# A change to a kernel

A Trainium2 kernel in Tile for eight cores. Each change is traced through the code before it is run; then its result is given, and at the end why.

## The inputs

From the reference program:

~~~python
D_MODEL = 1024
BATCH = 1
SEQ = 512
DEPTH = 1
N_META = 16
D_FF = 2816
EPS = 1e-6
FOURIER_GROUPS = 8
FOURIER_GROUP_DIM = 64
D_FOURIER = FOURIER_GROUPS * FOURIER_GROUP_DIM
D_SCONV = 512
SCONV_WIDTH = 3
DN_HEADS = 4
DN_HEAD_DIM = 128
D_DN = DN_HEADS * DN_HEAD_DIM
DN_CONV_WIDTH = 3
CHUNK = 64
N_BRANCH = 3
PROJ_SIZES = (D_FOURIER, 3 * D_SCONV, 3 * D_DN, D_DN, 2 * DN_HEADS, 2 * DN_HEADS, N_BRANCH * D_MODEL)
D_IN_PROJ = D_FOURIER + 3 * D_SCONV + 3 * D_DN + D_DN + 4 * DN_HEADS + N_BRANCH * D_MODEL
kernel_name = "hybrid_fourier_shortconv_gdn_encoder"
_drawn_inputs = setup_float32
def setup_float32(seed: int = 0) -> dict:
    key = jax.random.key(0)
    ks = jax.random.split(key, 20)
    f32 = jnp.float32
    def dense(k, shape, fan_in):
        return jax.random.normal(k, shape, f32) * fan_in ** -0.5
    x = jax.random.normal(ks[0], (BATCH, SEQ, D_MODEL), f32)
    meta_tokens = jax.random.normal(ks[1], (N_META, D_MODEL), f32)
    norm_gains = 1.0 + 0.05 * jax.random.normal(ks[2], (DEPTH, 6, D_MODEL), f32)
    ffn1_wi = dense(ks[3], (DEPTH, D_MODEL, 2 * D_FF), D_MODEL)
    ffn1_wo = dense(ks[4], (DEPTH, D_FF, D_MODEL), D_FF)
    ffn2_wi = dense(ks[5], (DEPTH, D_MODEL, 2 * D_FF), D_MODEL)
    ffn2_wo = dense(ks[6], (DEPTH, D_FF, D_MODEL), D_FF)
    w_in = dense(ks[7], (DEPTH, D_MODEL, D_IN_PROJ), D_MODEL)
    sconv_w = dense(ks[8], (DEPTH, SCONV_WIDTH, D_SCONV), SCONV_WIDTH)
    dn_conv_w = dense(ks[9], (DEPTH, DN_CONV_WIDTH, 3 * D_DN), DN_CONV_WIDTH)
    dn_A_log = jnp.log(jax.random.uniform(ks[10], (DEPTH, 2, DN_HEADS), f32, 1.0, 16.0))
    dt = jnp.exp(jax.random.uniform(ks[11], (DEPTH, 2, DN_HEADS), f32,
                                    math.log(1e-3), math.log(1e-1)))
    dn_dt_bias = dt + jnp.log(-jnp.expm1(-dt))
    dn_norm = 1.0 + 0.05 * jax.random.normal(ks[12], (DEPTH, DN_HEAD_DIM), f32)
    w_fourier = dense(ks[13], (DEPTH, D_FOURIER, D_MODEL), D_FOURIER)
    w_sconv_out = dense(ks[14], (DEPTH, D_SCONV, D_MODEL), D_SCONV)
    w_dn_out = dense(ks[15], (DEPTH, D_DN, D_MODEL), D_DN)
    w_out = dense(ks[16], (DEPTH, D_MODEL, D_MODEL), D_MODEL)
    return {"x": x, "meta_tokens": meta_tokens, "norm_gains": norm_gains,
            "ffn1_wi": ffn1_wi, "ffn1_wo": ffn1_wo, "ffn2_wi": ffn2_wi, "ffn2_wo": ffn2_wo,
            "w_in": w_in, "sconv_w": sconv_w, "dn_conv_w": dn_conv_w, "dn_A_log": dn_A_log,
            "dn_dt_bias": dn_dt_bias, "dn_norm": dn_norm, "w_fourier": w_fourier,
            "w_sconv_out": w_sconv_out, "w_dn_out": w_dn_out, "w_out": w_out}
def setup_float32(seed=0):
    import zlib
    import numpy as np
    out = dict(_drawn_inputs(seed))
    spreads = {}
    factors = {'dn_norm': 3.975}
    for name, (base, spread) in spreads.items():
        noise = np.random.default_rng([zlib.crc32(name.encode()), seed]).standard_normal(out[name].shape)
        drawn = base * np.exp(spread * noise) if base else spread * noise
        out[name] = __import__('jax').numpy.asarray(drawn.astype(out[name].dtype))
    for name, factor in factors.items():
        out[name] = (out[name] * factor).astype(out[name].dtype)
    return out
def setup_inputs():
    return {k: jnp.asarray(v).astype(jnp.bfloat16) for k, v in setup_float32(0).items()}
~~~

## The kernel

This version passes the check below. Parts that the changes do not touch are left out, as marked.

~~~python
import numpy as np
import ml_dtypes
import concourse.bass as bass
from concourse import mybir
BF = mybir.dt.bfloat16
F32 = mybir.dt.float32
ALU = mybir.AluOpType
ACT = mybir.ActivationFunctionType
G = [list(range(8))]
EPS = 1e-6
C = 88
NCH = 6
T = 528
# ... lines 14 to 16 left out
def _consts():
    cb = np.zeros((128, 128 + 128 + 8 * C + 128 + C), np.float32)
# ... lines 19 to 27 left out
    cb[0:C, 256 + 7 * C:256 + 8 * C] = np.where(c <= s, 0.0, -1e30)
    f = np.arange(64)
    ang = 2 * np.pi * ((f[:, None] * f[None, :]) % 64) / 64
    o = 256 + 8 * C
    cb[0:64, o:o + 64] = np.cos(ang) / 8
# ... lines 33 to 41 stand in the diff
    pm = np.zeros((128, 256), np.float32)
    p = np.arange(128)
    pm[:, 0:128] = (p[:, None] % 64) == (p[None, :] % 64)
    pm[:, 128:256] = np.eye(128)
    pc = np.zeros((8, 128, 8), np.float32)
# ... lines 47 to 54 left out
def kernel(tc, ins, outs):
# ... lines 56 to 58 left out
    dft_d = nc.inline_tensor(dft_np, name="kdft")
    cf_d = nc.inline_tensor(cf_np, name="kcf")
    pc_d = nc.inline_tensor(pc_np, name="kpc")
# ... lines 62 to 65 left out
    with tc.sbuf_pool(name="w", bufs=1) as wp:
        def load(shape, src, name, dtype=BF, eng=None):
# ... lines 68 to 70 left out
        def gate(dma, after):
            if after is not None:
                tc.add_manual_dep(dma.ins, after.ins.name, mybir.DependencyInfo(mybir.DependencyClass.Sync, mybir.DependencyReason.DATA), reason="dma order")
        tab = {"cur": None, "acts": []}
        def nosync(ins_, on):
            tc.add_manual_dep(ins_, on, mybir.DependencyInfo(mybir.DependencyClass.NoSync, mybir.DependencyReason.SCHED_ONLY), reason="table order")
        def table(name):
            p = nc.scalar.preload_act_table_set(name)
            if tab["cur"] is not None:
                nosync(p.ins, tab["cur"])
            for a_ in tab["acts"]:
                nosync(p.ins, a_)
            tab["cur"], tab["acts"] = p.ins.name, []
            return p
        def act_(**kw):
            i_ = nc.scalar.activation(**kw)
            if kw["func"] in (ACT.Ln, ACT.Exp, ACT.Silu, ACT.Tanh):
                nosync(i_.ins, tab["cur"])
                tab["acts"].append(i_.ins.name)
            return i_
        wz = wp.tile([128, 512], BF, name="wz")
        nc.vector.memset(wz[:], 0.0)
        def warm(dst, n, rhs=None, after=None):
            rhs = wz[:] if rhs is None else rhs
            for _ in range(n):
                m_ = nc.tensor.matmul(dst[:, 0:rhs.shape[-1]], lhsT=wz[:, 0:128], rhs=rhs, start=True, stop=True)
                if after is not None:
                    nosync(m_.ins, after)
                after = m_.ins.name
            return after
        LNEXP, EXPTANH, SILU = "natural_log_exp_and_others", "exp_and_others", "silu_and_others"
# ... lines 102 to 113 left out
        ident = ci[:, 0:128]
        ones = ci[:, 128:256]
        def load_wi(w, nm, after=None):
# ... lines 117 to 123 left out
        def load_wo(w, nm, after=None):
# ... lines 125 to 132 left out
        pc = load([128, 8], pc_d[bass.ds(pid, 1), :, :].rearrange("o p f -> (o p) f"), "pc", F32)
        for j in range(3):
            src = ins["dn_conv_w"][0].rearrange("t (j c) -> t j c", j=3)
# ... lines 136 to 146 left out
        cf = load([C, C + 128], cf_d[:, :], "cf", F32)
        cb = wp.tile([128, cb_np.shape[1]], BF, name="cb")
        nc.sync.dma_start(out=cb[:, 256:], in_=cb_d[:, 256:])
        wm = wp.tile([128, 8, 9 * 128], BF, name="wm")
        nc.gpsimd.memset(wm[:, :, 16:64], 0.0)
        wr = ins["w_in"][0].rearrange("(k p) f -> p k f", p=128)
        cols = [(0, 16, 4096), (64, 64, 3584 + zoff)]
# ... lines 154 to 172 stand in the diff
                            (wout[:, 0:4], ins["w_out"][0, 0:512].rearrange("(k p) d -> p k d", p=128)),
                            (wout[:, 4:8], ins["w_out"][0, 512:1024].rearrange("(k p) d -> p k d", p=128))):
                gate(nc.sync.dma_start(out=t_, in_=src), after)
        gcol = wp.tile([128, 48], F32, name="gcol")
        gc2 = wp.tile([128, 16], F32, name="gc2")
# ... lines 178 to 184 left out
        snp = [wp.tile([128, 16 * 66], BF, name=f"snp{i}") for i in range(4)]
        rcp = [wp.tile([128, 16 * 66], BF, name=f"rcp{i}") for i in range(4)]
# ... lines 187 to 190 left out
        def bank(ps, tag, dtype=F32):
            return ps.tile([128, 512 if dtype == F32 else 1024], dtype, name=tag + ("b" if dtype == BF else ""), tag=tag)
        rrow = wp.tile([128, 8, 66], BF, name="rrow")
        p0s = tc.psum_pool(name="psf1", bufs=6)
        ps = p0s.__enter__()
        psx_ = tc.psum_pool(name="psx1", bufs=1)
        px1 = psx_.__enter__()
        with tc.sbuf_pool(name="s0", bufs=2) as sp:
# ... lines 199 to 206 left out
            for i in range(5):
                src = xt[i]
# ... lines 209 to 247 left out
        def ffn(ps, wa, wb, wo, W, rrow, order, pre, mid, consume):
            H = 4 * W
            with tc.sbuf_pool(name="sf", bufs=2) as sp, tc.collective(replica_groups=G, shared_outs=[t[:] for t in rcp], sems=4) as cc:
# ... lines 251 to 279 left out
                for i, d in enumerate(order):
                    e = i // 2
                    py = [ps.tile([128, 512], F32, name="py", tag="pp") for _ in range(2)]
# ... lines 283 to 290 left out
                    if i % 2 == 1:
                        inc = cc.remote_dma_broadcast_einops(
                            rcp[e][:, 0:16 * W].rearrange("p (r d t) -> p r d t", d=2, t=W), snd,
                            remote_sem=cc.sems[e], rearrange="R p d S t -> S p R d t")
                for e in range(4):
                    cc.wait_inc(cc.sems[e], inc, acquire=[rcp[e][:]])
# ... lines 297 to 307 left out
        def norm_pair(ps, sp, piece, tags, W, gi, gn, mul, sq_scale):
# ... lines 309 to 335 left out
            def finish(pw):
# ... lines 337 to 342 left out
                r_, a_, r2_ = r[:, 0:W], a[:, 0:W], r2[:, 0:W]
# ... lines 344 to 367 left out
                with tc.collective(replica_groups=G, shared_outs=[t_[:] for t_ in hgt], sems=2) as cc:
                    for i in range(2):
                        inc = cc.remote_dma_broadcast_einops(hgt[i][:, 0:32 * W].rearrange("p (r f) -> p r f", r=8), hnp[i][:, 0:4 * W], remote_sem=cc.sems[i], repeat="R p f -> S p R f")
                    for i in range(2):
                        cc.wait_inc(cc.sems[i], inc, acquire=[hgt[i][:]])
# ... lines 373 to 379 stand in the diff
        def mid1():
            pt2 = px1.tile([128, 16], BF, name="pt2", tag="x0")
            nc.tensor.transpose(pt2[:], stg2[:], ident[0:16, 0:16])
            nc.vector.tensor_copy(gc2[:], pt2[:])
            po = px1.tile([128, 8, 66], BF, name="po", tag="x1")
            for d in range(8):
                nc.tensor.transpose(po[:, d, :], xown[:, 128 * d:128 * (d + 1)], ident[0:66, 0:66])
            nc.vector.tensor_copy(h_own[:], po[:])
            prep_h(px1, sp1, "x0", 66, 2)
        def piece1(e):
# ... lines 390 to 395 stand in the diff
        def consume1(e):
# ... lines 397 to 402 stand in the diff
        gv = gc2[:, 0:9].rearrange("p (j o) -> p j o", o=3)
# ... lines 404 to 414 stand in the diff
        psx_.__exit__(None, None, None)
        p0s.__exit__(None, None, None)
        sn1.__exit__(None, None, None)
        xpool.__exit__(None, None, None)
        gas = [snp[1 + b_][:, 0:512].rearrange("p (a t) -> p a t", a=8) for b_ in range(3)]
        gar = [rcp[1 + b_][:, 0:512].rearrange("p (a t) -> p a t", a=8) for b_ in range(3)]
        yz, yzr = [t_[:, 0:1024].rearrange("p (s b t) -> p s b t", s=8, t=64) for t_ in (snp[0], rcp[0])]
        zsn = wp.tile([128, 8, 64], BF, name="zsn")
        zrc = wp.tile([128, 8, 64], BF, name="zrc")
# ... lines 424 to 426 left out
        NM = [(0, 128), (128, 128), (256, 128), (384, 128), (512, 16)]
        U = slice(64, 128)
        def s3(ap):
            return ap.rearrange("p (s t) -> p s t", t=64)
        def w4(ap):
            return ap.rearrange("p (s t) -> p s t", s=4)
        def vw(p, n=66):
            return p[:, 0:4 * n].rearrange("p (s t) -> p s t", t=n)
        def cc_(t, n):
            return t[:, C * n:C * n + C]
        def ch(t, n):
            return t[n // 3][:, (n % 3) * C:(n % 3) * C + C]
# ... lines 439 to 444 left out
        idC = ident[0:C, 0:C]
        with tc.sbuf_pool(name="sm", bufs=1) as sp, tc.psum_pool(name="psm", bufs=1) as ps, tc.manual_schedule(engines={mybir.EngineType.PE}):
            mm_ = nc.tensor.matmul
            def pptile(dtype=F32):
                return ps.tile([128, 512 if dtype == F32 else 1024], dtype, name="pp" if dtype == F32 else "ppb", tag="pp", bufs=4)
# ... lines 450 to 461 stand in the diff
                while key not in V and fq:
                    fill(0.01)
            def g_proj(col, done, n=66):
                pp = [pptile(), pptile()]
                for k_ in range(8):
                    for hh in range(2):
                        m = mm_(pp[hh][:, 0:4 * n], lhsT=wm[:, k_, col:col + 128], rhs=H4(k_ // 4, 66)[:, 4 * hh:4 * hh + 4, k_ % 4, 0:n], start=(k_ == 0), stop=(k_ == 7))
                        if not first_mm:
                            first_mm.append(m)
                        yield 0.14
                done(pp)
# ... lines 473 to 475 left out
            def seq(fns, out, pp, rows=slice(0, 128)):
                for hh in range(2):
                    v = vw(pp[hh])[rows]
                    fns[hh](out=w4(out[:, 16 + 256 * hh:272 + 256 * hh]), in_=v[:, :, 0:64])
                    fns[hh](out=w4(out[:, 8 * hh:8 * hh + 8]), in_=v[:, :, 64:66])
            def xs_tile(j):
                xs = sp.tile([128, T + 2], BF, name=f"xs{j}")
                nc.gpsimd.memset(xs[:, 0:1], 0.0)
                nc.gpsimd.memset(xs[:, T + 1:T + 2], 0.0)
                return xs
# ... lines 486 to 492 stand in the diff
                xs = V["xs", j]
                sv = sp.tile([128, T], BF, name=f"sv{j}")
                for hh in range(2):
# ... lines 496 to 507 stand in the diff
                V["sv", j] = sv
            def g_ssq(j, nm, eng):
                sv = V["sv", j]
                sq = sp.tile([128, T], BF, name="sqq", bufs=2)
# ... lines 512 to 531 left out
            def ab_done(pp):
                V["ab"] = pp
            run(g_proj(0, ab_done))
            late_loads(first_mm[0])
# ... lines 536 to 542 stand in the diff
                nc.vector.tensor_copy(w4(abf[0:16, 16 + 256 * hh:272 + 256 * hh]), f_[:, :, 0:64])
                nc.vector.tensor_copy(w4(abf[0:16, 8 * hh:8 * hh + 8]), f_[:, :, 64:66])
                nc.scalar.copy(out=w4(abf[32:48, 256 * hh:256 * hh + 256]), in_=r_[:, ::-1, 63::-1])
                nc.scalar.copy(out=w4(abf[32:48, 512 + 8 * hh:520 + 8 * hh]), in_=r_[:, ::-1, 65:63:-1])
# ... lines 547 to 549 left out
            def k_done(pp):
                xs = xs_tile(1)
                tmp = sp.tile([128, T], BF, name="tmp")
                tm2 = sp.tile([128, T], BF, name="tm2")
                for hh in range(2):
                    f_, r_ = vw(pp[hh]), vw(pp[1 - hh])
                    for o_, i_ in ((tmp[:, 16 + 256 * hh:272 + 256 * hh], f_[:, :, 0:64]), (tmp[:, 8 * hh:8 * hh + 8], f_[:, :, 64:66])):
                        nc.scalar.activation(out=w4(o_), in_=i_, func=ACT.Copy, scale=ff)
                    for o_, i_ in ((tm2[:, 256 * hh:256 * hh + 256], r_[:, ::-1, 63::-1]), (tm2[:, 512 + 8 * hh:520 + 8 * hh], r_[:, ::-1, 65:63:-1])):
                        nc.vector.tensor_scalar(out=w4(o_), in0=i_, scalar1=fb, scalar2=None, op0=ALU.mult)
                nc.vector.tensor_tensor(out=xs[:, 1:T + 1], in0=tmp[:], in1=tm2[:], op=ALU.add)
                V["xs", 1] = xs
# ... lines 562 to 568 stand in the diff
            nc.vector.tensor_copy(adf[:, 1:2], adt[:, 1:2])
            act_(out=adf[:, 0:1], in_=adt[:, 0:1], func=ACT.Exp)
            xa = sp.tile([C, NCH], F32, name="xa")
            nc.vector.tensor_scalar(out=xa[:], in0=plc[:, :, 1], scalar1=adf[:, 1:2], scalar2=None, op0=ALU.add)
# ... lines 573 to 576 left out
            beta = sp.tile([C, NCH], F32, name="beta")
            act_(out=beta[:], in_=plc[:, :, 0], func=ACT.Exp, scale=-1.0)
            table(EXPTANH)
            gg = sp.tile([C, NCH], F32, name="gg")
# ... lines 581 to 591 left out
            gc = sp.tile([128, 2, NCH], F32, name="gc")
# ... lines 593 to 598 left out
            ET = sp.tile([C, NCH, C], F32, name="ET")
# ... lines 600 to 614 left out
            rk2 = sp.tile([C, NCH], F32, name="rk2")
# ... lines 616 to 618 left out
            AT = sp.tile([C, NCH, C], BF, name="AT")
# ... lines 620 to 622 left out
            Tt = [None, None]
            with tc.high_priority(2000):
                for hh in range(2):
                    q_ = slice(3 * hh, 3 * hh + 3)
# ... lines 627 to 629 left out
                    Tt[hh] = sp.tile([C, 3, C], BF, name=f"Tt{hh}", bufs=2)
                    nc.vector.tensor_tensor(out=Tt[hh][:], in0=AT[:, q_], in1=msk(0), op=ALU.mult)
            kbv = sp.tile([C, NCH, 256], BF, name="kbv")
            kd = sp.tile([C, NCH, 128], BF, name="kd")
            pk = bank(ps, "r0", BF)
            for n in range(NCH):
                nc.tensor.transpose(pk[0:C, 128 * n:128 * n + 128], cc_(k, n), ident)
            kt = sp.tile([C, NCH, 128], BF, name="kt")
            nc.scalar.copy(out=kt[:].rearrange("p a b -> p (a b)"), in_=pk[0:C, 0:768])
            egl = sp.tile([128, NCH], F32, name="egl")
# ... lines 640 to 646 stand in the diff
            def bcol(t):
# ... lines 648 to 654 stand in the diff
            nc.gpsimd.tensor_tensor(out=kd[:], in0=kt[:], in1=bcol(kds), op=ALU.mult)
            egr = sp.tile([128, T], BF, name="egr")
            rqr = sp.tile([128, T], BF, name="rqr")
# ... lines 658 to 672 stand in the diff
                rq = rnorm(V["vv", "q"], "q")
                nc.vector.tensor_scalar(out=rqb[:], in0=rq[:], scalar1=128.0 ** -0.5, scalar2=None, op0=ALU.mult)
                q = V["sv", 0]
                nc.gpsimd.tensor_tensor(out=qd[:], in0=q[:], in1=egr[:], op=ALU.mult)
                pat = [pptile(), pptile()]
                for n in range(NCH):
# ... lines 679 to 685 stand in the diff
                for n in range(NCH):
                    nc.tensor.transpose(pkv[0:C, 128 * n:128 * n + 128], cc_(v, n), ident)
# ... lines 688 to 696 stand in the diff
                prq = [pptile(), pptile()]
                for n in range(NCH):
                    mm_(ch(prq, n), lhsT=rqb[:, n:n + 1].to_broadcast([C, 128]), rhs=idC, start=True, stop=True)
                    yield 0.07
# ... lines 701 to 703 left out
            def b_done(pp):
# ... lines 705 to 708 left out
            def c_done(pp):
                hs = sp.tile([128, T], BF, name="hs", tag="tmp")
                seq((nc.scalar.copy, nc.scalar.copy), hs[U], pp, U)
                for hh in range(2):
                    vC = vw(pp[hh])[0:64]
# ... lines 714 to 728 stand in the diff
                V["cc"].wait_inc(V["cc"].sems[i_], 16, acquire=[t_[:]])
            def g_s():
                pyS = pptile()
                for o2 in range(3):
                    mm_(pyS[:], lhsT=dg[U, 9 + o2, :], rhs=chh[U, 16 + o2:528 + o2], start=(o2 == 0), stop=(o2 == 2))
                    yield 0.27
                for u in range(2):
                    q_ = slice(64 * u, 64 * u + 64)
# ... lines 737 to 756 stand in the diff
                sq = sp.tile([128, 8, 66], BF, name="sqh")
                nc.scalar.activation(out=sq[:, :, 0:64], in_=h_own[:, :, 0:64], func=ACT.Square)
                pr = pptile()
                for d in range(8):
                    mm_(pr[:, 0:64], lhsT=ones, rhs=sq[:, d, 0:64], start=(d == 0), stop=(d == 7))
                    yield 0.05
                nc.scalar.copy(out=sh[:, 0:64], in_=pr[:, 0:64])
                nc.gpsimd.tensor_tensor(out=hgp[:, :, 0:64], in0=h_own[:, :, 0:64], in1=gain(4).unsqueeze(2).to_broadcast([128, 8, 64]), op=ALU.mult)
            class late:
                def __init__(self, f):
                    self.f, self.g = f, None
# ... lines 768 to 774 stand in the diff
            for j in range(7):
                pxs, Xs, Tn = [None, None], [None, None], [None, None]
                with tc.high_priority(2000):
# ... lines 778 to 786 left out
                with tc.high_priority(2000):
                    for hh in range(2):
# ... lines 789 to 794 left out
                        if j > 0:
# ... lines 796 to 800 left out
                            Tt[hh] = Tn[hh]
                fill(0.42)
            wu = sp.tile([C, NCH, 256], BF, name="wu")
            GT = sp.tile([128, NCH, C], BF, name="GT", tag="AT")
            nA = sp.tile([128, NCH, 128], BF, name="nA")
# ... lines 806 to 884 stand in the diff
                act_(out=rn[:], in_=rn[:], func=ACT.Exp, scale=-0.5)
                nc.vector.tensor_tensor(out=od[:], in0=od[:], in1=zs[:], op=ALU.mult)
# ... lines 887 to 927 stand in the diff
            for u in range(2):
                for e in range(4):
                    for d in range(2):
                        for k_ in range(4 * u, 4 * u + 4):
                            m = mm_(pMs[e][:, 64 * d:64 * d + 64], lhsT=wout[:, k_, 256 * e + 128 * d:256 * e + 128 * d + 128], rhs=mg[:, k_, :], start=(k_ == 0 and d == 0), stop=(k_ == 7 and d == 1))
# ... lines 933 to 935 left out
            stepM, finishM = norm_pair(ps, sp, pieceM, [pptile(), pptile(), bank(ps, "r0")], 64, 3, 4, 1.0, 1.0)
# ... lines 937 to 940 left out
        with tc.sbuf_pool(name="sn2", bufs=1) as sp:
            hT = sp.tile([128, 512], F32, name="hT")
            p2s = tc.psum_pool(name="psf2", bufs=6)
            ps = p2s.__enter__()
# ... lines 945 to 964 left out
            if True:
                pss = ps.tile([128, 512], F32, name="pss", tag="pp")
                for e in range(4):
                    mm = nc.tensor.matmul(pss[:, 0:1], lhsT=pm[:, 0:128], rhs=ss[:, e:e + 1], start=(e == 0), stop=(e == 3))
# ... lines 969 to 978 left out
                with tc.collective(replica_groups=G, shared_outs=[t_[:] for t_ in fr], sems=2) as cc:
                    for i in range(2):
                        inc = cc.remote_dma_broadcast_einops(fr[i][:], fs[i][:], remote_sem=cc.sems[i], repeat="R p f -> S p R f")
# ... lines 982 to 987 left out
~~~

## The check

Each version is built for the chip and then run in the instruction-level simulator with its race detector on. The run must end, and the outputs must be finite and agree with the reference within bounds. A version can fail by a data race, a semaphore race, a deadlock, NaN or inf, wrong values, a read of memory that it has not written, or a refusal by the build. The simulator fills memory that was never written with NaN and refuses most reads of bytes that still belong to an earlier tile. Tile gives a tile its slot at its first write; tiles of one tag take their slots in the order in which the code first writes them, while other ready work may be reordered; a deadlock over slots is found when the kernel is built.

## Change 1, to the kernel above

~~~diff
--- before.py
+++ after.py
@@ -33,9 +33,12 @@
     cb[0:64, o + 64:o + 128] = -np.sin(ang) / 8
     l = np.arange(T)
     angl = 2 * np.pi * ((l[:, None] * l[None, 16:]) % T) / T
-    dft = np.zeros((640, 1024), np.float32)
-    dft[0:T, 0:512] = np.cos(angl) / np.sqrt(T)
-    dft[0:T, 512:] = np.sin(angl) / np.sqrt(T)
+    dft = np.zeros((640, 512), np.float32)
+    dft[0:256] = np.cos(angl[0:256])
+    dft[256:512] = np.sin(angl[1:257])
+    dft[512:521] = np.cos(angl[256:265])
+    dft[544:551] = np.sin(angl[257:264])
+    dft /= np.sqrt(T)
     cf = np.zeros((C, C + 128), np.float32)
     cf[:, 0:C] = (c <= s)
     cf[:, C:] = 1.0
@@ -154,19 +157,21 @@
         cols += [(128 * (1 + j), 128, 2048 + 512 * j + head * 128) for j in range(3)]
         cols += [(512, 64, pid * 64), (576, 64, 512 + pid * 64), (640, 64, 1024 + pid * 64), (704, 64, 1536 + pid * 64)]
         cols += [(768 + 128 * b_, 128, 4112 + 1024 * b_ + pid * 128) for b_ in range(3)]
-        for o, n, src in cols:
+        def load_cols(o, n, src, after=None):
             sl = wr[:, :, src:src + n] if isinstance(src, int) else wr[:, :, bass.ds(src, n)]
-            nc.sync.dma_start(out=wm[:, :, o:o + n], in_=sl)
+            gate(nc.sync.dma_start(out=wm[:, :, o:o + n], in_=sl), after)
+        for c3 in cols[:-3]:
+            load_cols(*c3)
         pm = load([128, 256], pm_d[:, :], "pm", F32)
         g5 = wp.tile([128, 4, 128], BF, name="g5")
         for hf in range(2):
             nc.sync.dma_start(out=g5[64 * hf:64 * hf + 64].rearrange("p e f -> p (e f)"), in_=ins["norm_gains"][0, 5, 512 * hf:512 * hf + 512].partition_broadcast(64))
-        dft = wp.tile([128, 5, 1024], BF, name="dft")
+        dft = wp.tile([128, 5, 512], BF, name="dft")
         wfs = wp.tile([128, 8, 1024], BF, name="wfs")
         wdn = wp.tile([128, 4, 1024], BF, name="wdn")
         wout = wp.tile([128, 8, 1024], BF, name="wout")
         def late_loads(after):
-            for t_, src in ((dft[:, 0:4], dft_d[0:512, :].rearrange("(k p) f -> p k f", p=128)), (dft[0:16, 4], dft_d[512:528, :]),
+            for t_, src in ((dft[:], dft_d[:, :].rearrange("(k p) f -> p k f", p=128)),
                             (wdn[:], ins["w_dn_out"][0].rearrange("(k p) d -> p k d", p=128)),
                             (wfs[:, 0:4], ins["w_fourier"][0].rearrange("(k p) d -> p k d", p=128)),
                             (wfs[:, 4:8], ins["w_sconv_out"][0].rearrange("(k p) d -> p k d", p=128)),
@@ -373,7 +378,7 @@
                 nc.gpsimd.tensor_tensor(out=t[:, :, 0:W], in0=t[:, :, 0:W], in1=r_.unsqueeze(1).to_broadcast([128, 8, W]), op=ALU.mult)
                 nc.gpsimd.tensor_tensor(out=h_own[:, :, 0:W], in0=h_own[:, :, 0:W], in1=t[:, :, 0:W], op=ALU.add)
             return step, finish
-        dg = wp.tile([128, 18, 128], BF, name="dg")
+        dg = wp.tile([128, 12, 128], BF, name="dg")
         ff, fb = pc[:, 0:1], pc[:, 1:2]
         sn1 = tc.sbuf_pool(name="sn1", bufs=1)
         sp1 = sn1.__enter__()
@@ -390,6 +395,7 @@
             p = px1.tile([128, 512], F32, name="py1", tag=f"x{e}") if e < 2 else ps.tile([128, 512], F32, name="py1", tag="pp")
             for R in range(8):
                 mm = nc.tensor.matmul(p[:, 0:132], lhsT=ident, rhs=rc4(e, 66)[:, R, :], start=(R == 0), stop=(R == 7))
+            lastp[0] = mm
             return p[:, 0:132].rearrange("p (d t) -> p d t", d=2), mm
         S1 = []
         step1, finish1 = norm_pair(None, sp1, piece1, S1, 66, 1, 2, 0.5, 1.0)
@@ -397,6 +403,10 @@
             if e == 0:
                 S1.extend(ps.tile([128, 512], F32, name="S", tag="pp") for _ in range(3))
             step1(e)
+            if e == 3:
+                for c3 in cols[-3:]:
+                    load_cols(*c3, after=lastp[0])
+        lastp = [None]
         ffn(ps, w1a, w1b, w1o, 66, rrow, list(range(8)), row0, mid1, consume1)
         finish1(px1.tile([128, 512], F32, name="pwz", tag="x0"))
         cw = wp.tile([128, 3, 3], F32, name="cw")
@@ -404,11 +414,7 @@
         nc.vector.tensor_scalar(out=cw[:], in0=gv, scalar1=ff, scalar2=None, op0=ALU.mult)
         nc.vector.scalar_tensor_tensor(out=cw[:], in0=gv[:, :, ::-1], scalar=fb, in1=cw[:], op0=ALU.mult, op1=ALU.add)
         for i in range(9):
-            if i // 3 == 1:
-                nc.vector.tensor_scalar(out=dg[:, i, :], in0=ident, scalar1=cw[:, i // 3, i % 3:i % 3 + 1], scalar2=None, op0=ALU.mult)
-            else:
-                for d_, f_ in ((i, ff), (12 + i % 3 + (3 if i > 5 else 0), fb)):
-                    nc.vector.tensor_scalar(out=dg[:, d_, :], in0=ident, scalar1=cw[:, i // 3, i % 3:i % 3 + 1], scalar2=f_, op0=ALU.mult, op1=ALU.mult)
+            nc.vector.tensor_scalar(out=dg[:, i, :], in0=ident, scalar1=cw[:, i // 3, i % 3:i % 3 + 1], scalar2=None, op0=ALU.mult)
         for i in range(3):
             for u in range(2):
                 nc.vector.tensor_scalar(out=dg[64:128, 9 + i, 64 * u:64 * u + 64], in0=ident[64:128, 64:128], scalar1=gc2[64:128, 10 + i:11 + i], scalar2=pc[64:128, 4 + u:5 + u], op0=ALU.mult, op1=ALU.mult)
@@ -450,12 +456,16 @@
             def t3(tag):
                 return tok3(bank(ps, tag)[0:C, 0:264])
             fq = []
-            def fill(us):
-                while fq and us > 0:
-                    try:
-                        us -= next(fq[0])
-                    except StopIteration:
-                        fq.pop(0)
+            def fill(us, idle=True):
+                while us > 0 and (fq or idle):
+                    if fq:
+                        try:
+                            us -= next(fq[0])
+                        except StopIteration:
+                            fq.pop(0)
+                    else:
+                        warm(pptile(), 1, rhs=wz[:, 0:264])
+                        us -= 0.14
             V = {}
             first_mm = []
             def need(*key):
@@ -486,7 +496,11 @@
             def evac(j):
                 def f(pp):
                     xs = xs_tile(j)
-                    seq((nc.scalar.copy, nc.vector.tensor_copy), xs[:, 1:T + 1], pp)
+                    xf = sp.tile([128, T], BF, name=f"xf{j}")
+                    xb = sp.tile([128, T], BF, name="xb")
+                    seq((nc.scalar.copy, nc.vector.tensor_copy), xf[:], pp)
+                    nc.gpsimd.tensor_scalar(out=xb[:], in0=xf[:, ::-1], scalar1=fb, scalar2=None, op0=ALU.mult)
+                    nc.gpsimd.scalar_tensor_tensor(out=xs[:, 1:T + 1], in0=xf[:], scalar=ff, in1=xb[:], op0=ALU.mult, op1=ALU.add)
                     V["xs", j] = xs
                 return f
             def g_conv(j, tags=None):
@@ -496,12 +510,8 @@
                     pcv = bank(ps, tags[hh]) if tags else pptile()
                     for o_ in range(3):
                         a_ = o_ + 264 * hh
-                        mm_(pcv[:, 0:264], lhsT=dg[:, 3 * j + o_, :], rhs=xs[:, a_:a_ + 264], start=(o_ == 0), stop=(o_ == 2 and j == 1))
+                        mm_(pcv[:, 0:264], lhsT=dg[:, 3 * j + o_, :], rhs=xs[:, a_:a_ + 264], start=(o_ == 0), stop=(o_ == 2))
                         yield 0.14
-                        if j != 1:
-                            b_ = T + 1 - a_
-                            mm_(pcv[:, 0:264], lhsT=dg[:, 12 + o_ + (3 if j == 2 else 0), :], rhs=xs[:, b_:b_ - 264 if b_ >= 264 else None:-1], start=False, stop=(o_ == 2))
-                            yield 0.14
                     th = sp.tile([128, 264], F32, name="th", bufs=2)
                     act_(out=th[:], in_=pcv[:, 0:264], func=ACT.Tanh, scale=0.5)
                     nc.vector.scalar_tensor_tensor(out=sv[:, 264 * hh:264 * hh + 264], in0=th[:], scalar=1.0, in1=pcv[:, 0:264], op0=ALU.add, op1=ALU.mult)
@@ -536,7 +546,9 @@
             w2a, w2b = load_wi(ins["ffn2_wi"], "w2", first_mm[0])
             w2o = load_wo(ins["ffn2_wo"], "w2o", first_mm[0])
             pp = V["ab"]
-            abf = sp.tile([48, T], F32, name="abf")
+            abf = sp.tile([48, T], BF, name="abf")
+            pcb = sp.tile([48, 2], BF, name="pcb")
+            nc.gpsimd.tensor_copy(pcb[:], pc[0:48, 2:4])
             nc.gpsimd.memset(abf[:], 0.0)
             for hh in range(2):
                 f_, r_ = vw(pp[hh])[0:16], vw(pp[1 - hh])[0:16]
@@ -562,7 +574,7 @@
             run(g_proj(256, k_done))
             plc = bank(ps, "s0")[0:C, 0:2 * NCH].rearrange("p (n j) -> p n j", j=2)
             for n in range(NCH):
-                mm_(plc[:, n, :], lhsT=abf[:, C * n:C * n + C], rhs=pc[0:48, 2:4], start=True, stop=True)
+                mm_(plc[:, n, :], lhsT=abf[:, C * n:C * n + C], rhs=pcb[:], start=True, stop=True)
             fq += [g_proj(128, evac(0)), g_proj(384, evac(2))]
             fill(1.6)
             adf = sp.tile([C, 2], F32, name="adf")
@@ -640,7 +652,9 @@
             act_(out=egl[:], in_=gc[:, 1, :], func=ACT.Exp)
             beg = sp.tile([C, NCH], F32, name="beg")
             act_(out=beg[:], in_=gc[0:C, 0, :], func=ACT.Exp)
-            nc.vector.tensor_tensor(out=beg[:], in0=beg[:], in1=beta[:], op=ALU.mult)
+            ecb = sp.tile([C, NCH], BF, name="ecb")
+            act_(out=ecb[:], in_=gc[0:C, 0, :], func=ACT.Exp)
+            nc.vector.scalar_tensor_tensor(out=beg[:], in0=beg[:], scalar=-1.0, in1=beta[:], op0=ALU.mult, op1=ALU.mult)
             kds = sp.tile([C, NCH], F32, name="kds")
             nc.vector.tensor_tensor(out=kds[:], in0=gc[0:C, 1, :], in1=gc[0:C, 0, :], op=ALU.subtract)
             act_(out=kds[:], in_=kds[:], func=ACT.Exp)
@@ -648,7 +662,7 @@
                 return t[:].unsqueeze(2).to_broadcast([C, NCH, 128])
             nc.gpsimd.tensor_tensor(out=kbv[:, :, 0:128], in0=kt[:], in1=bcol(beg), op=ALU.mult)
             rk = rnorm(vk, "k")
-            nc.vector.tensor_tensor(out=kds[:], in0=kds[:], in1=rk[:], op=ALU.mult)
+            nc.vector.tensor_tensor(out=kds[:], in0=kds[:], in1=rk2[:], op=ALU.mult)
             bv = sp.tile([C, NCH], F32, name="bv")
             nc.vector.tensor_tensor(out=bv[:], in0=rk[:], in1=vk[:], op=ALU.mult)
             nc.vector.scalar_tensor_tensor(out=bv[:], in0=bv[:], scalar=0.5, in1=beta[:], op0=ALU.mult, op1=ALU.mult)
@@ -658,15 +672,15 @@
             qd = sp.tile([128, T], BF, name="qd")
             aT = sp.tile([C, NCH, C], BF, name="aT")
             Bs = sp.tile([128, T], BF, name="Bs")
-            PQ = sp.tile([128, 5, 2, 128], BF, name="PQ")
+            PQ = sp.tile([128, 5, 128], BF, name="PQ")
             rqb = sp.tile([C, NCH], BF, name="rqb")
             def g_egr():
                 prw = [pptile(), pptile()]
                 for n in range(NCH):
-                    mm_(ch(prw, n), lhsT=gg[:, n:n + 1].to_broadcast([C, 128]), rhs=cf[:, 0:C], start=True, stop=True)
-                    yield 0.12
+                    mm_(ch(prw, n), lhsT=ecb[:, n:n + 1].to_broadcast([C, 128]), rhs=idC, start=True, stop=True)
+                    yield 0.05
                 for hh in range(2):
-                    act_(out=egr[:, 264 * hh:264 * hh + 264], in_=prw[hh][:, 0:264], func=ACT.Exp)
+                    nc.scalar.copy(out=egr[:, 264 * hh:264 * hh + 264], in_=prw[hh][:, 0:264])
             def g_q():
                 run_ = g_ssq(0, "q", nc.gpsimd)
                 yield from run_
@@ -679,7 +693,7 @@
                     mm_(ch(pat, n)[0:C], lhsT=cc_(k, n), rhs=cc_(q, n), start=True, stop=True)
                     yield 0.07
                 for n in range(NCH):
-                    nc.vector.scalar_tensor_tensor(out=aT[:, n, :], in0=ch(pat, n)[0:C], scalar=rk[:, n:n + 1], in1=ET[:, n, :], op0=ALU.mult, op1=ALU.mult)
+                    nc.vector.scalar_tensor_tensor(out=aT[:, n, :], in0=ch(pat, n)[0:C], scalar=rk2[:, n:n + 1], in1=ET[:, n, :], op0=ALU.mult, op1=ALU.mult)
             def g_v():
                 v = V["sv", 2]
                 pkv = pptile(BF)
@@ -688,9 +702,8 @@
                     yield 0.07
                 for n in range(NCH):
                     nc.scalar.activation(out=kbv[:, n, 128:256], in_=pkv[0:C, 128 * n:128 * n + 128], func=ACT.Copy, scale=bv[:, n:n + 1])
-                thz = sp.tile([128, 512], F32, name="thz", tag="abf")
+                thz = sp.tile([128, 512], F32, name="thz")
                 act_(out=thz[U], in_=zr[U], func=ACT.Tanh, scale=0.5)
-                table(LNEXP)
                 V["v",] = True
                 nc.vector.scalar_tensor_tensor(out=zsn[U], in0=s3(thz[U]), scalar=1.0, in1=s3(zr[U]), op0=ALU.add, op1=ALU.mult)
             def g_rq():
@@ -714,15 +727,25 @@
                     for a_, n_, i_ in ((16 + 256 * hh, 256, vC[:, :, 0:64]), (8 * hh, 8, vC[:, :, 64:66])):
                         nc.vector.tensor_tensor(out=w4(chh[U, 1 + a_:1 + a_ + n_]), in0=i_, in1=w4(hs[U, a_:a_ + n_]), op=ALU.mult)
             def g_pq():
-                pq2 = [pptile(), pptile()]
+                Bp = sp.tile([64, 288], BF, name="Bp")
+                Bm = sp.tile([64, 264], BF, name="Bm")
+                nc.gpsimd.memset(Bp[:, 265:288], 0.0)
+                nc.vector.tensor_copy(Bp[:, 0:265:264], Bs[0:64, 0:265:264])
+                nc.vector.tensor_tensor(out=Bp[:, 1:264], in0=Bs[0:64, 1:264], in1=Bs[0:64, 527:264:-1], op=ALU.add)
+                nc.vector.tensor_tensor(out=Bm[:, 0:263], in0=Bs[0:64, 1:264], in1=Bs[0:64, 527:264:-1], op=ALU.subtract)
+                yield 0.0
+                pq2 = pptile()
                 o_ = 256 + 8 * C
-                for t, (b0, n) in enumerate(NM):
-                    mm_(pq2[t // 4][0:n, b0 % 512:b0 % 512 + 128], lhsT=Bs[0:64, b0:b0 + n], rhs=cb[0:64, o_:o_ + 128], start=True, stop=True)
+                for t in range(4):
+                    b_ = (Bp, Bm)[t // 2]
+                    mm_(pq2[:, 64 * t:64 * t + 64], lhsT=b_[:, 128 * (t % 2):128 * (t % 2) + 128], rhs=cb[0:64, o_ + 64 * (t // 2):o_ + 64 * (t // 2) + 64], start=True, stop=True)
                     yield 0.07
+                mm_(pq2[0:32, 256:320], lhsT=Bp[:, 256:288], rhs=cb[0:64, o_:o_ + 64], start=True, stop=True)
+                mm_(pq2[32:39, 256:320], lhsT=Bm[:, 256:263], rhs=cb[0:64, o_ + 64:o_ + 128], start=True, stop=True)
+                yield 0.1
                 for u in range(2):
-                    fl = pc[:, 4 + u:5 + u]
-                    for t0, t1, n in ((0, 4, 128), (4, 5, 16)):
-                        nc.scalar.activation(out=PQ[0:n, t0:t1, :, 64 * u:64 * u + 64], in_=pq2[t0 // 4][0:n, 0:128 * (t1 - t0)].rearrange("p (t c f) -> p t c f", c=2, f=64), func=ACT.Copy, scale=fl[0:n])
+                    for t0, t1, n in ((0, 4, 128), (4, 5, 39)):
+                        nc.scalar.activation(out=PQ[0:n, t0:t1, 64 * u:64 * u + 64], in_=pq2[0:n, 64 * t0:64 * t1].rearrange("p (t f) -> p t f", f=64), func=ACT.Copy, scale=pc[0:n, 4 + u:5 + u])
             def a2a(i_, dst, src):
                 V["cc"].remote_dma_broadcast_einops(dst, src, remote_sem=V["cc"].sems[i_], rearrange="R p S f -> S p R f")
             def got(i_, t_):
@@ -737,20 +760,18 @@
                     nc.vector.tensor_tensor(out=yz[q_, :, 1, :], in0=s3(pyS[q_, :]), in1=s3(Bs[U, 16:528]), op=ALU.mult)
             def g_dft():
                 pyF = pptile()
-                for t, (b0, n) in enumerate(NM):
-                    for u in range(2):
-                        mm_(pyF[:], lhsT=PQ[0:n, t, u, :], rhs=dft[0:n, t, 512 * u:512 * u + 512], start=(t == 0 and u == 0), stop=(t == 4 and u == 1))
-                        yield 0.27
+                for t in range(5):
+                    n = 128 if t < 4 else 39
+                    mm_(pyF[:], lhsT=PQ[0:n, t, :], rhs=dft[0:n, t, :], start=(t == 0), stop=(t == 4))
+                    yield 0.27
                 nc.scalar.copy(out=yz[:, :, 0, :], in_=s3(pyF[:]))
                 V["yz",] = True
             def g_gate(b):
                 def done(pg):
                     for hh in range(2):
                         ge = sp.tile([128, 256], F32, name="ge", tag="th", bufs=2)
-                        act_(out=w4(ge[:]), in_=vw(pg[hh], 64), func=ACT.Exp, scale=-1.0)
-                        nc.vector.tensor_scalar(out=ge[:], in0=ge[:], scalar1=1e30, scalar2=None, op0=ALU.min)
-                        act_(out=ge[:], in_=ge[:], func=ACT.Ln, bias=1.0)
-                        act_(out=gas[b][:, 4 * hh:4 * hh + 4, :], in_=w4(ge[:]), func=ACT.Exp, scale=-1.0)
+                        act_(out=w4(ge[:]), in_=vw(pg[hh], 64), func=ACT.Tanh, scale=0.5)
+                        nc.gpsimd.tensor_scalar(out=gas[b][:, 4 * hh:4 * hh + 4, :], in0=w4(ge[:]), scalar1=1.0, scalar2=0.5, op0=ALU.add, op1=ALU.mult)
                     V["g", b] = True
                 yield from g_proj(768 + 128 * b, done, 64)
             def g_sh():
@@ -768,7 +789,7 @@
                 def __next__(self):
                     self.g = self.g or self.f()
                     return next(self.g)
-            fq += [late(lambda: g_conv(0)), late(g_egr), late(lambda: g_conv(2)), g_proj(512, b_done), late(g_q), late(g_v), late(g_rq), g_proj(640, c_done), late(g_pq), late(g_s), late(g_dft), g_gate(2), g_gate(0), g_gate(1), late(g_sh)]
+            fq += [late(lambda: g_conv(0)), late(g_egr), late(lambda: g_conv(2)), late(g_q), late(g_v), g_proj(512, b_done), late(g_rq), g_gate(0), g_proj(640, c_done), late(g_pq), g_gate(1), late(g_s), late(g_dft), g_gate(2), late(g_sh)]
             fill(4.2)
             cc_ctx = tc.collective(replica_groups=G, shared_outs=[t_[:] for t_ in rcp] + [orc[:], zrc[:]], sems=6)
             V["cc"] = cc_ctx.__enter__()
@@ -806,79 +827,93 @@
             ob = sp.tile([128, T], BF, name="ob", tag="MT")
             of = sp.tile([128, 512], BF, name="of")
             os_ = osn[:].rearrange("p s t -> p (s t)")
-            def pwu(n):
-                pw = bank(ps, "r0")
-                mm_(pw[0:C, 0:256], lhsT=Tt[n // 3][:, n % 3, :], rhs=kbv[:, n, :], start=True, stop=True)
-                if n % 2:
-                    nc.vector.tensor_scalar(out=wu[:, n, :], in0=pw[0:C, 0:256], scalar1=rk[:, n:n + 1], scalar2=None, op0=ALU.mult)
-                else:
-                    nc.scalar.activation(out=wu[:, n, :], in_=pw[0:C, 0:256], func=ACT.Copy, scale=rk[:, n:n + 1])
             def pga(n):
-                pg = bank(ps, "r1")
+                pg = bank(ps, f"r{(n + 1) % 2}")
                 if n < NCH - 1:
                     mm_(pg[:, 128:256], lhsT=wu[:, n, 0:128], rhs=kd[:, n, :], start=True, stop=True)
                 mm_(pg[:, 0:C], lhsT=wu[:, n, 0:128], rhs=aT[:, n, :], start=True, stop=True)
                 if n < NCH - 1:
-                    nc.scalar.activation(out=nA[:, n, :], in_=pg[:, 128:256], func=ACT.Copy, scale=-1.0)
-                nc.vector.tensor_tensor(out=GT[:, n, :], in0=cc_(qd, n), in1=pg[:, 0:C], op=ALU.subtract)
+                    nc.scalar.copy(out=nA[:, n, :], in_=pg[:, 128:256])
+                nc.vector.tensor_tensor(out=GT[:, n, :], in0=cc_(qd, n), in1=pg[:, 0:C], op=ALU.add)
             S = None
-            po = [None, None]
+            sent = set()
+            def flush():
+                for b in (0, 1, 2):
+                    if ("g", b) in V and b not in sent:
+                        sent.add(b)
+                        a2a(1 + b, gar[b], gas[b])
+                if ("yz",) in V and "yz" not in sent:
+                    sent.add("yz")
+                    a2a(0, rcp[0][:, 0:1024].rearrange("p (a f) -> p a f", a=8), snp[0][:, 0:1024].rearrange("p (a f) -> p a f", a=8))
             need("v")
+            a2a(5, zrc[:], zsn[:])
+            with tc.high_priority(2000):
+                for i, t_ in enumerate(("r0", "r1", "s0")):
+                    pw = bank(ps, t_)
+                    for n in (2 * i, 2 * i + 1):
+                        mm_(pw[0:C, 256 * (n % 2):256 * (n % 2) + 256], lhsT=Tt[n // 3][:, n % 3, :], rhs=kbv[:, n, :], start=True, stop=True)
+                    (nc.vector.tensor_copy if i == 1 else nc.scalar.copy)(out=wu[:, 2 * i:2 * i + 2, :].rearrange("p n f -> p (n f)"), in_=pw[0:C, 0:512])
             need("rq")
+            fill(0.3)
             with tc.high_priority(2000):
-                pwu(0)
-            fill(0.6)
-            with tc.high_priority(2000):
-                pwu(1)
+                pga(1)
+            po = [pptile(), pptile(), None]
             for n in range(NCH):
                 u_ = wu[:, n, 128:256]
-                fill(0.4)
                 with tc.high_priority(2000):
                     if n < NCH - 1:
-                        pS = bank(ps, "s0")
+                        pS = bank(ps, f"s{(n + 1) % 2}")
                         mm_(pS[:, 0:128], lhsT=kd[:, n, :], rhs=u_, start=True, stop=(n == 0))
                         if n > 0:
                             mm_(pS[:, 0:128], lhsT=nA[:, n, :], rhs=S[:], start=False, stop=True)
-                    if n % 3 == 0:
-                        po[n // 3] = bank(ps, "s1")
-                    mm_(ch(po, n), lhsT=u_, rhs=aT[:, n, :], start=True, stop=(n == 0))
-                    if n > 0:
-                        mm_(ch(po, n), lhsT=S[:], rhs=GT[:, n, :], start=False, stop=True)
-                    if n < NCH - 1:
                         S2 = sp.tile([128, 128], BF, name="S", bufs=3)
                         if n > 0:
                             nc.vector.scalar_tensor_tensor(out=S2[:], in0=S[:], scalar=egl[:, n:n + 1], in1=pS[:, 0:128], op0=ALU.mult, op1=ALU.add)
                         else:
                             nc.vector.tensor_copy(S2[:], pS[:, 0:128])
-                        S = S2
+                        pt_ = ch(po, n)
+                    else:
+                        po[2] = bank(ps, "s0")
+                        pt_ = po[2][:, 0:C]
+                    mm_(pt_, lhsT=u_, rhs=aT[:, n, :], start=True, stop=(n == 0))
+                    if n > 0:
+                        mm_(pt_, lhsT=S[:], rhs=GT[:, n, :], start=False, stop=True)
+                    S = S2
                     if n + 2 < NCH:
-                        pwu(n + 2)
-                    if n + 1 < NCH:
-                        pga(n + 1)
-                    if n % 3 == 2:
-                        hh = n // 3
-                        nc.vector.tensor_tensor(out=ob[:, 264 * hh:264 * hh + 264], in0=po[hh][:, 0:264], in1=rqr[:, 264 * hh:264 * hh + 264], op=ALU.mult)
-                        if hh == 0:
-                            nc.gpsimd.tensor_scalar(out=of[:, 0:248], in0=ob[:, 16:264], scalar1=ff, scalar2=None, op0=ALU.mult)
-                            nc.gpsimd.tensor_scalar(out=of[:, 248:512], in0=ob[:, 263::-1], scalar1=fb, scalar2=None, op0=ALU.mult)
+                        pga(n + 2)
+                    if n == 2:
+                        nc.vector.tensor_tensor(out=ob[:, 0:264], in0=po[0][:, 0:264], in1=rqr[:, 0:264], op=ALU.mult)
+                        nc.gpsimd.tensor_scalar(out=of[:, 0:248], in0=ob[:, 16:264], scalar1=ff, scalar2=None, op0=ALU.mult)
+                        nc.gpsimd.tensor_scalar(out=of[:, 248:512], in0=ob[:, 263::-1], scalar1=fb, scalar2=None, op0=ALU.mult)
+                    elif n == 4:
+                        nc.vector.tensor_tensor(out=ob[:, 264:440], in0=po[1][:, 0:176], in1=rqr[:, 264:440], op=ALU.mult)
+                if n < NCH - 1:
+                    fill(0.3)
             with tc.high_priority(2000):
-                nc.vector.scalar_tensor_tensor(out=os_[:, 0:248], in0=ob[:, 511:263:-1], scalar=fb, in1=of[:, 0:248], op0=ALU.mult, op1=ALU.add)
-                nc.vector.scalar_tensor_tensor(out=os_[:, 248:512], in0=ob[:, 264:528], scalar=ff, in1=of[:, 248:512], op0=ALU.mult, op1=ALU.add)
-            a2a(5, zrc[:], zsn[:])
+                nc.vector.tensor_tensor(out=ob[:, 440:528], in0=po[2][:, 0:C], in1=rqr[:, 440:528], op=ALU.mult)
+                for a_, b_ in ((72, 248), (0, 72)):
+                    nc.vector.scalar_tensor_tensor(out=os_[:, a_:b_], in0=ob[:, 511 - a_:511 - b_:-1], scalar=fb, in1=of[:, a_:b_], op0=ALU.mult, op1=ALU.add)
+                for a_, b_ in ((248, 424), (424, 512)):
+                    nc.vector.scalar_tensor_tensor(out=os_[:, a_:b_], in0=ob[:, a_ + 16:b_ + 16], scalar=ff, in1=of[:, a_:b_], op0=ALU.mult, op1=ALU.add)
             a2a(4, orc[:], osn[:])
+            flush()
+            while fq and ("g", 2) not in V:
+                fill(0.01)
+            table(LNEXP)
+            flush()
             got(5, zrc)
             got(4, orc)
             zs = sp.tile([128, 4, 64], BF, name="zs")
             nw = gc2[:, 9:10]
             nc.vector.tensor_scalar(out=zs[0:64], in0=zrc[U, 0:4, :], scalar1=nw[0:64], scalar2=0.5, op0=ALU.mult, op1=ALU.mult)
             nc.vector.tensor_scalar(out=zs[U], in0=zrc[U, 4:8, :], scalar1=nw[U], scalar2=0.5, op0=ALU.mult, op1=ALU.mult)
-            fill(3.4)
+            fill(1.0)
             with tc.high_priority(2000):
                 od = sp.tile([128, 4, 64], F32, name="od", tag="xs2")
                 nc.vector.tensor_tensor(out=od[:], in0=orc[:, 0:4, :], in1=orc[:, 4:8, :], op=ALU.add)
                 osq = sp.tile([128, 256], BF, name="osq")
                 nc.scalar.activation(out=osq[:], in_=od[:].rearrange("p h t -> p (h t)"), func=ACT.Square)
-                pn = bank(ps, "s0")
+                pn = bank(ps, "s1")
                 mm_(pn[:, 0:256], lhsT=ones, rhs=osq[:], start=True, stop=True)
                 rn = sp.tile([128, 256], F32, name="rno", tag="xs0")
                 act_(out=rn[:], in_=pn[:, 0:256], func=ACT.Ln, scale=1.0 / 128, bias=epsc[:])
@@ -887,41 +922,35 @@
                 og = sp.tile([128, 4, 64], BF, name="og")
                 nc.vector.tensor_tensor(out=og[:], in0=od[:], in1=rn[:].rearrange("p (h t) -> p h t", t=64), op=ALU.mult)
             need("yz")
-            a2a(0, rcp[0][:, 0:1024].rearrange("p (a f) -> p a f", a=8), snp[0][:, 0:1024].rearrange("p (a f) -> p a f", a=8))
-            for b in (2, 0, 1):
-                need("g", b)
-                a2a(1 + b, gar[b], gas[b])
-                if b == 2:
-                    got(0, rcp[0])
-                elif b == 0:
-                    got(3, rcp[3])
+            flush()
+            fill(100.0, False)
             got(1, rcp[1])
             got(2, rcp[2])
+            got(3, rcp[3])
+            got(0, rcp[0])
             cc_ctx.__exit__(None, None, None)
-            fill(100.0)
             fs_ = sp.tile([128, 4, 2, 64], BF, name="fs_", tag="xs1")
             nc.vector.tensor_tensor(out=fs_[:], in0=yzr[:, 0::2], in1=yzr[:, 1::2], op=ALU.add)
             mg = sp.tile([128, 8, 64], BF, name="mg", tag="qd")
-            m1 = sp.tile([128, 8, 64], F32, name="m1", tag="abf")
+            m1 = sp.tile([128, 8, 64], F32, name="m1", tag="thz")
             m2 = sp.tile([128, 8, 64], F32, name="m2", tag="ETb")
+            pFS = [pptile(), pptile()]
+            for d in range(8):
+                for c_ in range(2):
+                    for P in range(4):
+                        mm_(pFS[c_][:, 64 * d:64 * d + 64], lhsT=wfs[:, 4 * c_ + P, 128 * d:128 * d + 128], rhs=fs_[:, P, c_, :], start=(P == 0), stop=(P == 3))
             pDs = [bank(ps, f"r{u}") for u in range(2)]
             for d in range(8):
                 pD = pDs[d // 4][:, 0:256].rearrange("p (d t) -> p d t", t=64)
                 for h_ in range(4):
                     mm_(pD[:, d % 4, :], lhsT=wdn[:, h_, 128 * d:128 * d + 128], rhs=og[:, h_, :], start=(h_ == 0), stop=(h_ == 3))
-            pFS = [pptile(), pptile()]
-            for d in range(8):
-                for c_ in range(2):
-                    for P in range(4):
-                        mm_(pFS[c_][:, 64 * d:64 * d + 64], lhsT=wfs[:, 4 * c_ + P, 128 * d:128 * d + 128], rhs=fs_[:, P, c_, :], start=(P == 0), stop=(P == 3))
+            for o_, c_ in ((m1, 0), (m2, 1)):
+                nc.vector.tensor_tensor(out=o_[:], in0=s3(pFS[c_][:]), in1=gar[c_], op=ALU.mult)
             for u in range(2):
                 q_ = slice(4 * u, 4 * u + 4)
-                t3_ = [pDs[u][:, 0:256], pFS[0][:, 256 * u:256 * u + 256], pFS[1][:, 256 * u:256 * u + 256]]
-                for b, o_ in ((2, m2), (0, m1)):
-                    nc.vector.tensor_tensor(out=o_[:, q_], in0=t3_[(b + 1) % 3].rearrange("p (d t) -> p d t", t=64), in1=gar[b][:, q_], op=ALU.mult)
                 nc.gpsimd.tensor_tensor(out=m2[:, q_], in0=m2[:, q_], in1=m1[:, q_], op=ALU.add)
                 m3 = sp.tile([128, 4, 64], F32, name="m3", bufs=2)
-                nc.vector.tensor_tensor(out=m3[:], in0=t3_[2].rearrange("p (d t) -> p d t", t=64), in1=gar[1][:, q_], op=ALU.mult)
+                nc.vector.tensor_tensor(out=m3[:], in0=pDs[u][:, 0:256].rearrange("p (d t) -> p d t", t=64), in1=gar[2][:, q_], op=ALU.mult)
                 nc.vector.tensor_tensor(out=mg[:, q_], in0=m2[:, q_], in1=m3[:], op=ALU.add)
             pMs = [pptile(), pptile(), bank(ps, "s0"), bank(ps, "s1")]
             last = []
~~~

### Trace

1. Hunks in order.
- `_consts`: `dft` becomes 640x512, folded.
- `load_cols`: the last three `wm` columns are deferred. The `dft` tile becomes [128,5,512] with one load.
- `dg` goes from 18 to 12 slots. `piece1` stores `lastp`, and `consume1` loads at e == 3. The fb diagonals are dropped.
- `fill` gains idle `warm` matmuls on tag pp.
- `evac` builds `xf`, `xb` and `xs`. `g_conv` loses its reversed taps.
- `abf` is BF, and `pcb` is new.
- `ecb` is new, `beg` is negated, and `kds` and `aT` use `rk2`.
- `PQ` shrinks, `g_egr` uses `ecb`, and `thz` has its own tag.
- `g_pq` and `g_dft` are folded. The gates use Tanh. The queue order changes.
- The chunk loop is rewritten over r0, r1, s0, s1 and pp. `flush` is new, and so are the send and wait orders.
- The tail products are reordered, and `m1` moves to tag thz.

2. DFT fold. Does each row of `dft` meet its own row of `PQ`? `Bs[0:64, 527:264:-1]` covers 527..265, which is 263 columns, against 1..263, so column l meets 528-l. `Bp[:, 0:265:264]` copies 0 and 264.
- Tiles 0 and 1 are `Bp` 0..255 against `cos(angl[0:256])`.
- Tiles 2 and 3 are `Bm` 0..255, that is l = 1..256, against `sin(angl[1:257])`.
- Tile 4: `Bp[:, 256:288]` fills partitions 0..31. Columns 256..264 are live, 265..287 are the memset zeros, and `dft[512:521]` is nine cosine rows. `Bm[:, 256:263]` fills partitions 32..38 with l = 257..263, and `dft[544:551]` is seven rows.

The count 39 closes exactly. Cosine is even and sine odd under l to 528-l, so the sum and the difference are the right folds.

3. PSUM in `g_pq`. One bank holds columns 0..319. The two tail matmuls write different quadrants, start partitions 0 and 32, in the same columns. The Trainium skill's PSUM page says `first_mm` clears bits but not data, and nothing accumulates here. ScalarE reads 0:39 of columns 256:320, all written. `Bm` column 263 is never written and never read.

4. Convolution flip. Old tap: `b_ = T + 1 - a_`, so index i of the reversed stream was xs[529-i]. New: xs[1+i] takes xf[527-i] times fb, which old code held at xs[528-i]; with index 1+i, 529-(1+i) = 528-i. They match. `cw` already mixes forward and reversed taps, and slots 9..11 still serve `g_s`, so 12 slots suffice. The pad columns come from `xs_tile`. The GpSimd operands are all SBUF. Its `scalar_tensor_tensor` is new for that engine in the printed lines; the Trainium skill does not say whether it is taken.

5. Deferred columns. `lastp = [None]` stands before `ffn`, so the closure is bound. At e == 3 each DMA waits on a matmul already issued, and `gate` also accepts None. Columns 768..1151 are read only by `g_gate`, later. No cycle appears.

6. `abf` and `pcb` are both BF, so the `plc` operands agree. `pcb` is written before its reads, and rows 16..31 keep the memset zeros. bf16 logits cost about 0.4%.

7. Who writes `zr` now that `g_v` precedes `g_proj(512, b_done)`? Its definition is left out. The column table puts z at wm columns 64..127, which belong to `g_proj(0, ab_done)`, and columns 512 and 576 give the two halves of `Bs`. So `zr` comes from the first projection, and the new order does not starve it. `g_pq` still follows `b_done`, and `g_s` follows `c_done`.

8. Scaling. Old products were (wu rk)(kd rk) and (wu rk)(aT rk). Now wu is bare, while kd and aT carry `rk2`. They agree if `rk2` is rk squared; lines 616 to 618 are left out. `bv` still carries rk·vk·beta, which puts rk[j] squared on one side of AT, consistent with that. Negative `beg` flips w, so `nA` becomes a copy and `GT` an add. `egr`: `ecb` against the identity gives exp(gc) per column, as before.

9. Chunk loop.
- `pga(1)` precedes the loop; trips 0..3 issue `pga(2..5)`. Trip 1 reads `nA[1]` and `GT[1]`, both ready.
- pS: n = 0 s1, n = 1 s0, n = 4 s1; `po[2]` takes s0 at n = 5, after pS of n = 3.
- pg: n = 1 r0, n = 2 r1, after the `wu` copies out of r0 and r1.
- `S` is read by the second `pt_` matmul before `S = S2`. At n = 5, S2 is trip 4's.
- Output: 0:264, then 264:440 at n = 4, then 440:528.
- `os_`: 72:248 reads ob 439..264, 176 elements; 0:72 reads 511..440; 248:424 reads 264..439; 424:512 reads 440..527.

10. Do the pp slots deadlock? There are four. `po[0]` and `po[1]` hold two at most; a filler holds two at most (`g_proj`, `pat`, `prq`) and needs no third to finish. An idle `warm` tile has no reader and frees after its matmul.

11. Tables. `g_gate` needs Tanh while EXPTANH is current. `table(LNEXP)` follows `("g", 2) not in V`, and g_gate(2) is the last Tanh user in the queue; `g_sh` uses Square and copies. `nosync` holds each act between its tables.

12. Sends. `sent` keeps each of sems 0..3 to one `a2a`; 4 and 5 are sent once each. By g_gate(2), g0, g1 and yz are all in V, so the second `flush` sends all. `zsn` is written in the same `next` that sets `V["v",]`, before `a2a(5...)`. All waits come after their sends.

13. Tail. m1 = pFS[0]·gar[0], m2 = pFS[1]·gar[1], m3 = pD·gar[2]: the old three products. `thz` and `m1` are both 2048 bytes. `dft` and `dg` shrink by 6656 bytes, more than `xf0`, `xf2`, `xb`, `Bp`, `Bm` and `thz` add (6320), and `PQ` and `abf` shrink too.

14. Weighing. The riskiest new access is tile 4 of `PQ`, closed by the zero memset and the 32-partition placement. What remains open is the hidden value of `rk2` and the GpSimd operation. Neither printed line shows a fault, so a pass is forecast.

Verdict before the run: it passes the check (chance of passing: 77 in 100).

### Result

The version was refused by the build.

~~~text
ValueError: I-961: Engine Pool is invalid for TensorScalarPtr instruction. Must be DVE. A scalar_tensor_tensor runs only on the Vector engine (DVE), and the compiler refuses the program. Use nc.vector.scalar_tensor_tensor
~~~

## Why change 1 failed

Another version passed the same check. Against the failing version:

~~~diff
--- before.py
+++ after.py
@@ -500,7 +500,7 @@
                     xb = sp.tile([128, T], BF, name="xb")
                     seq((nc.scalar.copy, nc.vector.tensor_copy), xf[:], pp)
                     nc.gpsimd.tensor_scalar(out=xb[:], in0=xf[:, ::-1], scalar1=fb, scalar2=None, op0=ALU.mult)
-                    nc.gpsimd.scalar_tensor_tensor(out=xs[:, 1:T + 1], in0=xf[:], scalar=ff, in1=xb[:], op0=ALU.mult, op1=ALU.add)
+                    nc.vector.scalar_tensor_tensor(out=xs[:, 1:T + 1], in0=xf[:], scalar=ff, in1=xb[:], op0=ALU.mult, op1=ALU.add)
                     V["xs", j] = xs
                 return f
             def g_conv(j, tags=None):
~~~

The message names the rule: `Engine Pool is invalid for TensorScalarPtr instruction. Must be DVE`, with the gloss that a `scalar_tensor_tensor` runs only on the Vector engine.

Change 1 rewrote `evac`. Where the old body filled `xs` directly through `seq`, the new one builds `xf`, forms `xb` with `nc.gpsimd.tensor_scalar`, and combines them with `nc.gpsimd.scalar_tensor_tensor(out=xs[:, 1:T + 1], in0=xf[:], scalar=ff, in1=xb[:], ...)`. The last call puts that instruction on the Pool engine, so the compiler refuses the program before any run. The call stands in `evac(j)`, which is queued as `evac(0)` and `evac(2)`. It is the only `nc.gpsimd.scalar_tensor_tensor` in the printed lines; the other printed uses are on `nc.vector`.

The repair changes one word, `nc.gpsimd` to `nc.vector`, on that line. Operands and arithmetic stay the same, so it cures the cause: the instruction now sits on the engine the rule demands. The neighbouring `nc.gpsimd.tensor_scalar` stays in the version that passed, so a plain `tensor_scalar` with a pointer scalar is accepted on Pool.

On a chip. The build refuses this version, so no program exists and nothing reaches a chip.

The trace in hindsight. Step 4 met the very line and let it go: "Its `scalar_tensor_tensor` is new for that engine in the printed lines; the Trainium skill does not say whether it is taken." Step 14 then named "the GpSimd operation" as open and still forecast a pass. Step 4 checked only that the operands lie in SBUF. Step 14's "Neither printed line shows a fault" is a false step: the printed `nc.gpsimd.scalar_tensor_tensor` call is the fault, and tile 4 of `PQ`, which step 14 ranked riskiest, is unchanged in the version that passed.

The printed code gave a warning: every other `scalar_tensor_tensor` is on `nc.vector`, while `nc.gpsimd` carries only `tensor_tensor`, `tensor_scalar`, `tensor_copy` and `memset`. That is a hint; the rule itself came with the message.

Step 13's sums hold. `dft` saves 5120 bytes and `dg` 1536, which is 6656. The new tiles add 3 × 1056 + 576 + 528 + 2048 = 6320, with `thz` rightly counted in full because it leaves the `abf` slot for its own; step 13 leaves out only the small `pcb` and `ecb`, 4 and 12 bytes. The conclusion on space stands.

To carry over. When a change moves a fused operation such as `scalar_tensor_tensor` to `nc.gpsimd`, check the instruction itself against that engine, not only the memory of its operands. An operation that the kernel issues nowhere else on that engine deserves weight in the forecast.
